# A change to a kernel

A Trainium2 kernel in raw Bass. Each change is traced through the code before it is run; then its result is given, and at the end why.

## The inputs

From the reference program:

~~~python
D_MODEL = 1024
BATCH = 1
SEQ = 256
DEPTH = 2
HEAD_DIM = 64
ATT_WIDTH = D_MODEL // 2
ATT_HEADS = ATT_WIDTH // HEAD_DIM
SG_WIDTH = D_MODEL // 4
SG_GROUPS = 4
SG_GROUP_DIM = SG_WIDTH // SG_GROUPS
CONV_WIDTH = D_MODEL // 4
MIX_WIDTH = ATT_WIDTH + SG_WIDTH + CONV_WIDTH
Q_OFF = 0
K_OFF = Q_OFF + ATT_WIDTH
V_OFF = K_OFF + ATT_WIDTH
SGU_OFF = V_OFF + ATT_WIDTH
SGV_OFF = SGU_OFF + SG_WIDTH
CA_OFF = SGV_OFF + SG_WIDTH
CG_OFF = CA_OFF + CONV_WIDTH
IN_COLS = CG_OFF + CONV_WIDTH
MOBA_BLOCK = 256
MOBA_TOPK = 3
Q_CHUNK = 128
SG_CHUNK = 128
CONV_TAPS = 31
ROPE_THETA = 10000.0
N_EXPERTS = 16
N_EXPERT_GROUPS = 4
EXPERTS_PER_GROUP = N_EXPERTS // N_EXPERT_GROUPS
TOP_K = 2
D_EXPERT = D_MODEL // 2
LN_EPS = 1e-5
NEG = -1e30
DEEPNORM_ALPHA = (2.0 * DEPTH) ** 0.25
DEEPNORM_BETA = (8.0 * DEPTH) ** -0.25
kernel_name = "hymba_moba_gmlp_conformer_grouped_moe"
_drawn_inputs = setup_inputs
def setup_inputs(seed: int = 0) -> dict:
    key = jax.random.key(seed)
    ks = jax.random.split(key, 24)
    f32 = jnp.float32
    nrm = lambda k, shape, sc: jax.random.normal(k, shape, f32) * sc
    gain = lambda k, shape: 1.0 + 0.02 * jax.random.normal(k, shape, f32)
    return {
        "x": jax.random.normal(ks[0], (BATCH, SEQ, D_MODEL), f32),
        "ln_in_g": gain(ks[1], (D_MODEL,)),
        "ln_in_b": nrm(ks[2], (D_MODEL,), 0.02),
        "w_in": nrm(ks[3], (DEPTH, D_MODEL, IN_COLS), D_MODEL ** -0.5),
        "w_out": nrm(ks[4], (DEPTH, MIX_WIDTH, D_MODEL), MIX_WIDTH ** -0.5 * DEEPNORM_BETA),
        "sg_ln_g": gain(ks[5], (DEPTH, SG_WIDTH)),
        "sg_ln_b": nrm(ks[6], (DEPTH, SG_WIDTH), 0.02),
        "sg_w": nrm(ks[7], (DEPTH, SG_GROUPS, SG_CHUNK, SG_CHUNK), SG_CHUNK ** -0.5),
        "sg_b": gain(ks[8], (DEPTH, SG_GROUPS, SG_CHUNK)),
        "conv_w": nrm(ks[9], (DEPTH, CONV_TAPS, CONV_WIDTH), CONV_TAPS ** -0.5),
        "conv_b": nrm(ks[10], (DEPTH, CONV_WIDTH), 0.02),
        "conv_ln_g": gain(ks[11], (DEPTH, CONV_WIDTH)),
        "conv_ln_b": nrm(ks[12], (DEPTH, CONV_WIDTH), 0.02),
        "ln_mix_g": gain(ks[13], (DEPTH, D_MODEL)),
        "ln_mix_b": nrm(ks[14], (DEPTH, D_MODEL), 0.02),
        "w_router": nrm(ks[15], (D_MODEL, N_EXPERTS), D_MODEL ** -0.5),
        "router_bias": nrm(ks[16], (N_EXPERTS,), 0.01),
        "w_gate": nrm(ks[17], (DEPTH, N_EXPERTS, D_MODEL, D_EXPERT), D_MODEL ** -0.5),
        "w_up": nrm(ks[18], (DEPTH, N_EXPERTS, D_MODEL, D_EXPERT), D_MODEL ** -0.5),
        "w_down": nrm(ks[19], (DEPTH, N_EXPERTS, D_EXPERT, D_MODEL), D_EXPERT ** -0.5 * DEEPNORM_BETA),
        "ln_ffn_g": gain(ks[20], (DEPTH, D_MODEL)),
        "ln_ffn_b": nrm(ks[21], (DEPTH, D_MODEL), 0.02),
    }
def setup_inputs(seed=0):
    import zlib
    import numpy as np
    out = dict(_drawn_inputs(seed))
    spreads = {}
    factors = {'sg_ln_g': 14.596,
     'sg_ln_b': 17.202,
     'sg_b': 4.627,
     'conv_b': 3.012,
     'conv_ln_g': 4.413,
     'conv_ln_b': 8.0}
    for name, (base, spread) in spreads.items():
        noise = np.random.default_rng([zlib.crc32(name.encode()), seed]).standard_normal(out[name].shape)
        drawn = base * np.exp(spread * noise) if base else spread * noise
        out[name] = __import__('jax').numpy.asarray(drawn.astype(out[name].dtype))
    for name, factor in factors.items():
        out[name] = (out[name] * factor).astype(out[name].dtype)
    return out
~~~

## The kernel

This version passes the check below. Parts that the changes do not touch are left out, as marked.

~~~python
import math
from contextlib import ExitStack
import numpy as np
import concourse.bass as bass
from concourse import mybir
ALU = mybir.AluOpType
ACT = mybir.ActivationFunctionType
AX_X = mybir.AxisListType.X
AX_XY = mybir.AxisListType.XY
F32 = mybir.dt.float32
BF16 = mybir.dt.bfloat16
I32 = mybir.dt.int32
F32R = mybir.dt.float32r
P = 128
SEQ = 256
TB = SEQ // P
D = 1024
KC = D // P
DEPTH = 2
HD = 64
# ... lines 21 to 28 left out
EXPERTS = 16
EGROUPS = 4
PER_GROUP = EXPERTS // EGROUPS
DE = 512
FC = DE // P
PAIRS = EXPERTS // 2
SLOTS = 64
# ... lines 36 to 40 left out
BANK = 512
STRIP = 32
UNIT = 4096
RING = 9
MORE_RING = 8
SLABS = 5 + 2
PAIR_UNITS = 6
LAYER_UNITS = SLABS + PAIR_UNITS * PAIRS
SLAB_COLS = [2048, 0, 512, 1536, 1024]
GROUP = 4
# ... lines 51 to 60 stand in the diff
T_WRT = 0
T_COS = T_WRT + KC * STRIP
T_SIN, T_IOTA, T_TIE, T_ID, T_FOLD = T_COS + 64, T_COS + 128, T_COS + 192, T_COS + 208, T_COS + 336
COL_NORMS = 2 * DEPTH
T_COL = T_FOLD + EXPERTS
T_TAPS = T_COL + COL_NORMS * 2 * KC
# ... lines 67 to 78 left out
def small_table(ln_in_g, ln_in_b, conv_w, conv_b, sg_b, ln_mix_g, ln_mix_b, w_router, router_bias, ln_ffn_g, ln_ffn_b):
    t = np.zeros((P, T_COLS), np.float32)
    half = HD // 2
# ... lines 82 to 93 left out
    norms = [(ln_in_g, ln_in_b)]
# ... lines 95 to 121 left out
        pairs = units[l, SLABS:].reshape(PAIRS, PAIR_UNITS, P, UNIT)
# ... lines 123 to 127 left out
def trunk(nc, x, units, small_cols, order_cols, ln_rows, branch_rows, sgw_cols, out):
    with ExitStack() as ctx:
        def sb(name, shape, dt=F32):
            return ctx.enter_context(nc.sbuf_tensor(name, [P] + shape, dt))
        def sem(name):
            return ctx.enter_context(nc.semaphore(name))
        bank = [ctx.enter_context(nc.psum_tensor(f"bank{i}", [P, BANK], F32)) for i in range(8)]
# ... lines 135 to 137 left out
        acc = h
        mix = sb("mix", [TB, D])
        mix_at = nc.sbuf_base - 4 * TB * D
        normal = mix
        xT_area = sb("xT_area", [KC * SEQ])
        xT = xT_area[:, :].rearrange("p (c t) -> p c t", c=KC)
# ... lines 144 to 154 left out
        ln_par = sb("ln_par", [2, D])
# ... lines 156 to 165 left out
        col_par = loaded[:, T_COL:T_TAPS].rearrange("p (n i c) -> p n i c", n=COL_NORMS, i=2)
# ... lines 167 to 174 left out
        stats = sb("stats", [TB, 2, 6])
        mv = sb("mv", [TB, 2])
# ... lines 177 to 179 left out
        rstd = sb("rstd", [n_ln])
# ... lines 181 to 190 left out
        slot_gate = sb("slot_gate", [2])
# ... lines 192 to 203 left out
        hidT = area_b[:, 1536:2048].rearrange("p (c s) -> p c s", c=FC)
        unread = area_b[:, 2464:2720]
        orders = area_b[:, 0:3 * P]
# ... lines 207 to 227 left out
        in_hi = [nc.alloc_sbuf_tensor_at(f"in_hi{i}", [P, BANK], F32R, offset=at) for i, at in enumerate(in_hi_at)]
        in_after = [max((j + 1 for j in range(i) if in_hi_at[j] == at), default=0) for i, at in enumerate(in_hi_at)]
        in_slots = sorted({(l * LAYER_UNITS + 1 + n) % RING for l in range(DEPTH) for n in range(4)})
        in_lo = {at: nc.alloc_sbuf_tensor_at(f"in_lo{at}", [P, UNIT], F32R, offset=ring_at + 4 * UNIT * at) for at in in_slots}
        xe = nc.alloc_sbuf_tensor_at("xe", [P, KC, GROUP * P], F32, offset=xT_at)
        pick = nc.alloc_sbuf_tensor_at("pick", [P, TB, GROUP * P], F32R, offset=area_a_at + 8192)
        back = nc.alloc_sbuf_tensor_at("back", [P, TB, P], F32R, offset=area_b_at + 1024)
# ... lines 235 to 240 stand in the diff
        fold = loaded[:, T_FOLD:T_FOLD + EXPERTS]
        tie = loaded[:, T_TIE:T_TIE + 16].rearrange("p (i j) -> p i j", i=4)
# ... lines 243 to 245 left out
        par_in = sem("par_in")
        out_done = sem("out_done")
        landed = [sem(f"landed{i}") for i in range(RING)]
        first_half_in = sem("first_half_in")
        used = sem("used")
        casts = sem("casts")
        pool_const = sem("pool_const")
        sgw_in = sem("sgw_in")
        sgw_masked = sem("sgw_masked")
# ... lines 255 to 260 stand in the diff
        ln_rstd = sem("ln_rstd")
        tr_pe = sem("tr_pe")
        tr_act = sem("tr_act")
        tr_dve = sem("tr_dve")
        sig_ready = sem("sig_ready")
        gain_step = sem("gain_step")
# ... lines 267 to 311 left out
        rows_kept = sem("rows_kept")
# ... lines 313 to 315 left out
        class Pass:
            def __init__(self, name, used_sem, landed_sems, unit0, used0, pair0, rounds):
# ... lines 318 to 324 left out
                self.used = used_sem
# ... lines 326 to 332 left out
        passes = []
        for l in range(DEPTH):
            m = Pass("main", used, landed, l * LAYER_UNITS + SLABS, l * LAYER_UNITS + SLABS, l * PAIRS, 1)
            m.s = main_sems
            more_used = sem(f"more{l}_used")
            more_landed = [sem(f"more{l}_landed{i}") for i in range(MORE_RING)]
            o = Pass("more", more_used, more_landed, 0, MORE_RING, 0, ROUNDS - 1)
# ... lines 340 to 345 stand in the diff
            pe.wait_ge(landed[n % RING], 16 * (n // RING + 1))
        def bcast_row(ap1d, n):
# ... lines 348 to 350 left out
        def _(sp):
            for b in range(TB):
                sp.dma_start(h[:, b, :], x[0, b * P:(b + 1) * P, :]).then_inc(x_in[b], 16)
            sp.dma_start(loaded, small_cols).then_inc(table_in, 16)
            def load_slab(l, i, n):
                if n >= RING:
                    sp.wait_ge(used, n - RING + 1)
                src = units[l, i]
# ... lines 359 to 363 left out
            def load_pairs(l, ps, pairs, rnd, it):
                for j in range(pairs):
                    for u in range(PAIR_UNITS):
                        k = PAIR_UNITS * j + u
                        turn = rnd * (ITERS * GROUP * PAIR_UNITS) + it * (GROUP * PAIR_UNITS)
# ... lines 369 to 372 left out
                        at = (ps.unit0 + k) % ps.ring
                        if ps.main:
                            src = units[l, SLABS + k]
                        else:
                            src = units[l, bass.ds(it * (GROUP * PAIR_UNITS) + (SLABS + k), 1)].rearrange("o p n -> p (o n)")
                        sp.dma_start(ring[:, at, :], src).then_inc(ps.landed[at], 16)
            for l in range(DEPTH):
                main, more = passes[l]
                for i in range(SLABS):
                    load_slab(l, i, l * LAYER_UNITS + i)
                    if l == 0 and i == 1:
                        sp.dma_start(orders, order_cols).then_inc(small_in, 16)
                load_pairs(l, main, PAIRS, 0, 0)
                if l == DEPTH - 1:
                    sp.wait_ge(h_ready, 2 * TB * DEPTH)
                    sp.dma_start(ln_par[:, :, :].rearrange("p i n -> p (i n)"), bcast_row(ln_rows[2 * DEPTH], 2 * D)).then_inc(par_in, 16)
                sp.wait_ge(routed, l + 1)
                n = sp.value_load(fullest[0:1, l:l + 1], min_val=0, max_val=SEQ)
                with sp.If(n > SLOTS):
                    sp.wait_ge(used, (l + 1) * LAYER_UNITS)
                    sp.sem_inc(more.used, MORE_RING)
                    with sp.Fori(0, ROUNDS - 1) as rnd:
                        with sp.Fori(0, ITERS) as it:
                            load_pairs(l, more, GROUP, rnd, it)
# ... lines 397 to 406 stand in the diff
            def keep_clock(at, n):
# ... lines 408 to 415 stand in the diff
                    mm.then_inc(tr_pe, 1)
            def sum_strips():
                for n in range(DEPTH):
                    for c in range(KC):
                        q = c % 4 * STRIP
                        mm = pe.matmul(bank[5][q:q + STRIP, 2 * n:2 * n + 2], w_rt[:, c, :], col_par[:, 2 * n + 1, :, c],
                                       start=c < 4, stop=c >= 4)
                mm.then_inc(shift_pe, 1)
            def sum_rows():
                pe.wait_ge(shift_copied, 1)
                for n in range(DEPTH):
                    for i in range(2):
                        at = (2 * n + i) * EXPERTS
                        mm = pe.matmul(bank[7][:, at:at + EXPERTS], strip_sums[:, n, i:i + 1].to_broadcast([P, P]), fold,
                                       start=True, stop=True)
                mm.then_inc(shift_pe, 1)
# ... lines 432 to 449 left out
            def in_product(l, i, b):
                n, c = i // KC, i % KC
                dst = bank[5] if n == 3 else bank[(0, 2, 6)[n] + b]
                last = b == TB - 1 and c == KC - 1
# ... lines 454 to 473 left out
            def experts(l, ps, pairs, rnd, it):
# ... lines 475 to 477 left out
                def nth(name, j, k=1, per=1):
                    pe.wait_ge(s[name], pairs_before * per + ((ps.pair0 + j) * per + k))
# ... lines 480 to 530 left out
                def gate_up(j):
                    g, at = j // GROUP, (j % GROUP) * P
                    for u in range(4):
# ... lines 534 to 550 left out
                        mm.then_inc(ps.used, 1)
# ... lines 552 to 556 left out
                def down(j):
                    nth("hidT", j)
                    if ps.main and j == 0:
                        wait_xe(0, KC)
                    for n in range(2):
                        w = landed_unit(PAIR_UNITS * j + 4 + n).rearrange("p (k e n) -> p k e n", k=FC, e=2)
                        for k in range(FC):
                            if ps.main and j == pairs - 1 and n == 1 and k == 2:
                                combine(j, (0, 1))
                            for e in range(2):
                                mm = pe.matmul(bank[5 + n][e * SLOTS:(e + 1) * SLOTS, :], hidT[:, k, e * SLOTS:(e + 1) * SLOTS],
                                               w[:, k, e, :], start=k == 0, stop=k == FC - 1)
                        mm.then_inc(ps.used, 1)
                def added(j, k):
                    nth("added", j, k - (2 * l if ps.main else 0), 4)
# ... lines 572 to 583 stand in the diff
                        if banks[k] == COMB_BANKS[k] and k >= 2:
# ... lines 585 to 594 stand in the diff
                    first_pair(n_hi)
                    first_pair(n_lo)
                else:
                    gather(0, range(0, 4))
                for j in range(pairs):
                    if ps.main and j == pairs - 1:
# ... lines 601 to 622 left out
                else:
                    combine(pairs - 1, range(4))
                return fullest_here
            def more_rounds(l):
                with pe.Fori(0, ROUNDS - 1) as rnd:
                    with pe.Fori(0, ITERS) as it:
                        experts(l, passes[l][1], GROUP, rnd, it)
# ... lines 630 to 651 stand in the diff
                        in_product(l, i, b)
                pe.wait_ge(conv_step, CB * TAPS * (l + 1))
                for b in range(TB):
                    for cb in range(CB):
                        mm = pe.transpose(bank[4][:, b * CV + cb * P:b * CV + (cb + 1) * P],
                                          conv[:, cb, b * P:(b + 1) * P], ident)
# ... lines 658 to 671 left out
                for par in range(2):
                    pe.matmul(bank[6 + par][:, :], ident_bf[:, :],
                              mask_bf[:, P:2 * P].unsqueeze(1).to_broadcast([P, 4, P]), start=True, stop=False,
                              skip_group_check=True)
# ... lines 676 to 683 left out
                for i in range(4):
                    pe.matmul(bank[i][:, :].rearrange("p (h k) -> p h k", h=2)[:, :, P:2 * P], ident_bf[:, :],
                              mask_bf[:, P:2 * P].unsqueeze(1).to_broadcast([P, 2, P]), start=True, stop=False,
                              skip_group_check=True)
# ... lines 688 to 787 left out
            keep_clock(5, KEEP_START)
            pe.wait_ge(table_in, 16)
            sum_strips()
            layers_from(0)
        @block.scalar
# ... lines 793 to 810 stand in the diff
                n = l * LAYER_UNITS + 1 + i // KC
                if i % KC == 0:
# ... lines 813 to 815 left out
                if i == 3 * KC:
                    act.wait_ge(used, l * LAYER_UNITS + 1)
# ... lines 818 to 829 left out
            def half_turned(l, b, half):
                act.wait_ge(tr_pe, 4 * (3 * l + 2) + 2 * b + half + 1)
                act.activation(xT[:, 4 * half:4 * half + 4, b * P:(b + 1) * P],
                               bank[2 * b + half][:, :].rearrange("p (c t) -> p c t", c=4), ACT.Copy).then_inc(tr_act, 1)
            def strips_out(l, b):
                act.wait_ge(strips_pe, TB * l + b + 1)
                act.activation(part_logits[:, b, :], bank[4 + 2 * b][:, 0:P], ACT.Copy).then_inc(strips_copied, 1)
            def x_high(l):
                for half in range(2):
                    for b in range(TB):
                        act.wait_ge(tr_pe, 4 * (3 * l + 1) + TB * half + b + 1)
                        act.activation(x_hi[:, 4 * half:4 * half + 4, b * P:(b + 1) * P],
# ... lines 842 to 848 stand in the diff
                pairs_before = rnd * PAIRS + it * GROUP
                groups_before = rnd * ITERS + it
                units_before = pairs_before * PAIR_UNITS
                def nth(name, j, k=1, per=1):
                    act.wait_ge(s[name], pairs_before * per + ((ps.pair0 + j) * per + k))
                def tokens(g, chunks, cols):
                    at = slice(0, P) if cols == P else slice(P, GROUP * P) if cols < GROUP * P else slice(0, GROUP * P)
                    for c in chunks:
                        done = (l * ps.chunks + (0 if cols == P else (g + 1) * KC) if ps.main else g * KC)
                        act.wait_ge(s["gathered"], groups_before * ps.chunks + (done + (c // 2 * 2 + 2 if cols == P else c + 1)))
                        if cols == P:
                            src = bank[FIRST_BANKS[c // 2]][:, c % 2 * P:(c % 2 + 1) * P]
                        elif cols < GROUP * P:
                            src = bank[REST_BANKS[c % 4]][:, 0:cols]
                        else:
                            src = bank[c % 2][:, :]
                        act.activation(xe[:, c, at], src, ACT.Identity,
                                       scale=col_par[:, 2 * l + 1, 0, c:c + 1], bias=col_par[:, 2 * l + 1, 1, c:c + 1])\
                           .then_inc(s["xe"], 1)
                for j in range(pairs):
# ... lines 869 to 875 left out
                    act.activation(unread, bank[j % 2][:, 0:SEQ], ACT.Copy, accum_out=slot_gate[:, j % 2:j % 2 + 1])\
                       .then_inc(s["slot_gate"], 1)
                    if ps.main and j == 0:
                        tokens(0, range(4, KC), 3 * P)
                    nth("slot_gate", j)
                    if ps.main and j == 0:
# ... lines 882 to 887 stand in the diff
            act.wait_ge(table_in, 16)
            act.wait_ge(shift_pe, 1)
# ... lines 890 to 896 stand in the diff
                    act.activation(router_rows[:, :, :, :],
                                   bank[7][:, 0:2 * DEPTH * EXPERTS].rearrange("p (l i e) -> p l i e", l=DEPTH, i=2),
                                   ACT.Copy).then_inc(shift_copied, 1)
                for i in range(IN_AHEAD[l]):
                    in_w_high(l, i)
                act.wait_ge(used, l * LAYER_UNITS + 1)
# ... lines 903 to 924 left out
                for qb in range(TB):
                    act.wait_ge(max_ready, TB * l + qb + 1)
                    for hd in range(HEADS):
                        if qb == 0:
                            src, dst = bank[6 + hd % 2][:, (hd // 2) * P:(hd // 2 + 1) * P], prob0[:, hd, :]
                        else:
                            src = bank[2 * (hd // 4) + hd % 2][:, (hd // 2 % 2) * SEQ:(hd // 2 % 2 + 1) * SEQ]
# ... lines 932 to 970 left out
        def _(pool):
            norms = [0]
            def inverse_deviations(n):
                for _ in range(n):
                    i = norms[0]
                    norms[0] += 1
                    pool.wait_ge(ln_var, i + 1)
                    pool.tensor_tensor(rstd[:, i:i + 1], var_eps[:, i:i + 1], half_neg[:, :], ALU.pow)\
                        .then_inc(ln_rstd, 1)
            pool.memset(half_neg[:, :], -0.5).then_inc(pool_const, 1)
            pool.memset(ones_bf[:, :], 1.0).then_inc(pool_const, 1)
# ... lines 982 to 990 stand in the diff
                pool.tensor_tensor(h[:, b, :], h[:, b, :], ln_par[:, 1, :], ALU.add).then_inc(h_ready, 1)
            def router_weights(n):
                pool.tensor_tensor(w_rt_gain[:, n, :, :], w_rt,
                                   col_par[:, 2 * n + 1, 0, :].unsqueeze(2).to_broadcast([P, KC, STRIP]),
                                   ALU.mult).then_inc(w_rt_scaled, 1)
            def in_w_low(l, i):
                pool.wait_ge(in_hi_ready, IN_DONE[l] + i + 1)
                at, cols = (l * LAYER_UNITS + 1 + i // KC) % RING, slice(i % KC * BANK, (i % KC + 1) * BANK)
                pool.tensor_tensor(in_lo[at][:, cols], ring[:, at, cols], in_hi[i][:, :].bitcast(F32),
                                  ALU.subtract).then_inc(in_lo_ready, 1)
# ... lines 1001 to 1008 left out
            for l in range(DEPTH):
# ... lines 1010 to 1023 left out
                                   pattern=[[0, GROUPS], [1, P]], channel_multiplier=-1).then_inc(sgw_masked, 1)
                inverse_deviations(TB)
# ... lines 1026 to 1032 stand in the diff
                if l < DEPTH - 1:
# ... lines 1034 to 1039 stand in the diff
            def mark(ins):
                steps[0] += 1
                ins.then_inc(dve_step, 1)
                return steps[0]
            def step(ins):
                dve.wait_ge(dve_step, mark(ins))
            norms = [0]
            def norm_stats(src, b, width):
                parts = max(1, width // BANK)
# ... lines 1049 to 1053 left out
            def norm_variance(b, parts):
                i = norms[0]
                norms[0] += 1
                step(dve.bn_aggr(mv[:, b, :], stats[:, b, 0:parts, :]))
                dve.tensor_scalar(var_eps[:, i:i + 1], mv[:, b, 1:2], EPS, None, ALU.add).then_inc(ln_var, 1)
                return i
            def norm_apply(i, src, dst, b, gain, shift, signal):
                step(dve.scalar_tensor_tensor(out=dst, in0=src, scalar=mv[:, b, 0:1], in1=gain,
                                              op0=ALU.subtract, op1=ALU.mult))
                dve.wait_ge(ln_rstd, i + 1)
                dve.scalar_tensor_tensor(out=dst, in0=dst, scalar=rstd[:, i:i + 1], in1=shift,
                                         op0=ALU.mult, op1=ALU.add).then_inc(signal, 1)
            def norm_center(i, src, b):
# ... lines 1067 to 1072 stand in the diff
                    norm_apply(i[b], src(b), dst(b), b, gain, shift, signal)
            def half_turned(l, b):
# ... lines 1075 to 1087 stand in the diff
                    for half in range(2):
                        x = slice(4 * half, 4 * half + 4), slice(b * P, (b + 1) * P)
                        ins = dve.tensor_tensor(xi_lo[l][:, x[0], x[1]], xT[:, x[0], x[1]],
                                                xi_hi[l][:, x[0], x[1]].bitcast(F32), ALU.subtract)
                    ins.then_inc(xi_lo_ready, 1)
            def w_low(l, i):
                dve.wait_ge(w_hi_ready, 2 * KC * l + i + 1)
                w, c = w_split[i % SPLITS], OUT_CHUNKS[i % KC]
                dve.tensor_tensor(w[:, 1, :], unit_at(l * LAYER_UNITS + 5 + i // KC)[:, c * BANK:(c + 1) * BANK],
                                  w[:, 0, :].bitcast(F32), ALU.subtract).then_inc(w_lo_ready, 1)
            def x_low(l):
                for half in range(2):
                    dve.wait_ge(tr_pe, 4 * (3 * l + 1) + 3 + half)
# ... lines 1101 to 1112 left out
            def residual(l, b, n):
                half = h[:, b, n * BANK:(n + 1) * BANK]
# ... lines 1115 to 1127 left out
            def rotary_products(l, i):
                for b in range(TB):
# ... lines 1130 to 1132 left out
                    for t0, dst in ((T_COS, by_cos[b]), (T_SIN, by_sin[b])):
                        angle = loaded[:, t0 + b * 32:t0 + (b + 1) * 32].unsqueeze(1).to_broadcast([P, 16, 32])
                        ins = dve.tensor_tensor(dst.rearrange("p (h d) -> p h d", d=HD // 2), src, angle, ALU.mult)
                    ins.then_inc(rot_products, 1)
            def routing(l):
# ... lines 1138 to 1180 left out
                for b in range(TB):
                    ins = dve.scalar_tensor_tensor(out=slot[:, b, :], in0=bank[5][:, b * 16:(b + 1) * 16], scalar=1.0,
# ... lines 1183 to 1207 left out
            def experts(l, ps, pairs, rnd, it):
# ... lines 1209 to 1212 left out
                def nth(name, j, k=1, per=1):
                    dve.wait_ge(s[name], pairs_before * per + ((ps.pair0 + j) * per + k))
# ... lines 1215 to 1253 left out
                for j in range(pairs):
                    nth("silu", j)
                    dve.wait_ge(ps.used, units_before + (ps.used0 + PAIR_UNITS * j + 4))
                    dve.tensor_tensor(hid, silu, bank[3][:, :], ALU.mult).then_inc(s["hid"], 1)
# ... lines 1258 to 1262 left out
                    dve.tensor_copy(hidT, bank[2][:, :].rearrange("p (c s) -> p c s", c=FC)).then_inc(s["hidT"], 1)
                    if j:
                        add_back(j - 1, (2, 3))
                    nth("slot_gate", j)
                    dve.tensor_scalar(back[:, :, :], bank[j % 2][:, 0:SEQ].rearrange("p (b t) -> p b t", b=TB), 0.0, None,
                                      ALU.is_gt).then_inc(s["back"], 1)
                    if j + 1 < pairs:
                        if (j + 1) % GROUP == 0:
# ... lines 1271 to 1276 stand in the diff
                                                 scalar=slot_gate[:, j % 2:j % 2 + 1], in1=y_hi[:, half].bitcast(F32),
                                                 op0=ALU.mult, op1=ALU.subtract).then_inc(s["y_lo"], 1)
# ... lines 1279 to 1304 stand in the diff
                    dve.wait_ge(small_in, 16)
                    dve.tensor_copy(before_bf[:, :], orders[:, 0:P]).then_inc(casts, 1)
                    dve.tensor_copy(ident_bf[:, :], ident).then_inc(casts, 1)
# ... lines 1308 to 1314 left out
                for k in range(TAPS):
                    for cb in range(CB):
                        n = CB * k + cb
                        tap = tapsT[:, cb, l * TAPS + k:l * TAPS + k + 1]
                        src = glu[:, cb, k:k + SEQ]
# ... lines 1320 to 1322 left out
                        else:
                            dve.wait_ge(conv_step, CB * TAPS * l + n - 1)
                            ins = dve.scalar_tensor_tensor(out=(conv if k == TAPS - 1 else sums)[:, cb, :], in0=src, scalar=tap,
# ... lines 1326 to 1351 left out
                for b in range(TB):
                    for g in range(GROUPS):
                        ins = dve.scalar_tensor_tensor(
# ... lines 1355 to 1382 left out
                norm_center(i1, h[:, 1, :], 1)
                if l == 0:
                    dve.wait_ge(shift_copied, 2)
                router_scores(l, 0, i0)
                router_scores(l, 1, i1)
# ... lines 1388 to 1416 stand in the diff
    for l in range(DEPTH):
        rows += [ln_mix_g[l], ln_mix_b[l], ln_ffn_g[l], ln_ffn_b[l]]
# ... lines 1419 to 1428 left out
def kernel(**inputs):
# ... lines 1430 to 1433 left out
    for name, a in layouts(**{name: np.asarray(a) for name, a in inputs.items()}).items():
        a = np.ascontiguousarray(a)
        arrays[f"in_{name}"] = a
        args.append(nc.dram_tensor(f"in_{name}", a.shape, mybir.dt.from_np(a.dtype), kind="ExternalInput").ap())
    args.append(nc.dram_tensor("out_0", (1, SEQ, D), F32, kind="ExternalOutput").ap())
# ... lines 1439 to 1441 left out
~~~

## The check

Each version is built for the chip and then run in the instruction-level simulator with its race detector on. The run must end, and the outputs must be finite and agree with the reference within bounds. A version can fail by a data race, a semaphore race, a deadlock, NaN or inf, wrong values, a read of memory that it has not written, or a refusal by the build. The simulator fills memory that was never written with NaN and refuses most reads of bytes that still belong to an earlier tile. The race detector takes semaphore waits and drains, with what follows from them, as order. Queue order serves between TensorE's matmuls and transposes, except in the row-tile case below; on another engine it does not order a compute instruction's write after an earlier compute instruction's read, whatever the distance. It also counts as data races, when nothing orders them, two engines on one PSUM bank and 32-partition quadrant, reads included; two matmuls from different row tiles of one tiling mode into one bank and quadrant; and two Pool instructions in which different Q7 cores both read or both write the same 16 partitions, the cores being counted from each operand's start partition. A wait on an engine's compute instruction covers its earlier compute instructions. Most reads of SBUF or PSUM bytes last written under another tensor's name are refused, padding included.

## Change 1, to the kernel above

~~~diff
--- before.py
+++ after.py
@@ -51,10 +51,13 @@
 TURNS = GROUP * PAIR_UNITS // MORE_RING
 ITERS = PAIRS // GROUP
 assert GROUP * PAIR_UNITS % MORE_RING == 0
-KEEP_START, KEEP_ROUTER, KEEP_SLOTS, KEEP_TURN = 14, 18, 6, 12
+KEEP_START, KEEP_ROUTER, KEEP_SLOTS, KEEP_TURN = 14, 18, 6, 8
 FIRST_BANKS = (0, 1, 4, 6)
 REST_BANKS = (1, 4, 7, 6)
 GATHERS = {"main": (3 * KC, 3 * TB), "more": (KC, TB)}
+ACT_COLUMNS = ((0, 0), (0, 1), (1, 0), (1, 1), (0, 2), (1, 2), (0, 3), (1, 3))
+DVE_COLUMNS = ((0, 4), (0, 5), (0, 6), (1, 4), (1, 5), (0, 7), (1, 6), (1, 7))
+SLAB_CHUNKS = (0, 1, 4, 5, 2, 6, 3, 7)
 COMB_BANKS, LAST_COMB_BANKS = (7, 4, 7, 4), (7, 4, 2, 3)
 TURNED = 4 * TB
 TR_ACT, TR_DVE = TURNED + 3, TURNED + 1
@@ -235,6 +238,7 @@
         n_hi = nc.alloc_sbuf_tensor_at("n_hi", [P, TB, D], F32R, offset=uv_at)
         n_lo = nc.alloc_sbuf_tensor_at("n_lo", [P, TB, D], F32R, offset=uv_at + 4 * TB * D)
         y_hi = nc.alloc_sbuf_tensor_at("y_hi", [P, D], F32R, offset=mix_at)
+        y_last = mix[:, 0, BANK:D]
         y_lo = nc.alloc_sbuf_tensor_at("y_lo", [P, D], F32R, offset=mix_at + 4 * D)
         ident = loaded[:, T_ID:T_ID + P]
         iota = loaded[:, T_IOTA:T_IOTA + SLOTS]
@@ -255,6 +259,8 @@
         rows_in = sem("rows_in")
         pads_ready = sem("pads_ready")
         norm_ready = sem("norm_ready")
+        input_ready = sem("input_ready")
+        pool_result = sem("pool_result")
         h_ready = sem("h_ready")
         result_ready = sem("result_ready")
         ln_var = sem("ln_var")
@@ -340,6 +346,8 @@
             o.s = moe_sems(f"more{l}")
             o.s["renumber"] = sem(f"more{l}_renumber")
             passes.append((m, o))
+        def columns_made(columns, b, c=None):
+            return 1 + max(i for i, (b1, c1) in enumerate(columns) if b1 == b and c in (None, c1))
         def unit_at(n):
             return ring[:, n % RING, :]
         def wait_unit(pe, n):
@@ -397,10 +405,10 @@
                     sp.wait_ge(more.used, MORE_RING + (ROUNDS - 1) * PAIRS * PAIR_UNITS)
             sp.wait_ge(result_ready, 1)
             sp.dma_start(out[0, 0:P, :], h[:, 0, :]).then_inc(out_done, 16)
-            for n in range(2):
-                half = slice(n * BANK, (n + 1) * BANK)
-                sp.wait_ge(result_ready, n + 2)
-                sp.dma_start(out[0, P:2 * P, half], h[:, 1, half]).then_inc(out_done, 16)
+            sp.wait_ge(pool_result, 1)
+            sp.dma_start(out[0, P:2 * P, 0:BANK], h[:, 1, 0:BANK]).then_inc(out_done, 16)
+            sp.wait_ge(result_ready, 2)
+            sp.dma_start(out[0, P:2 * P, BANK:D], h[:, 1, BANK:D]).then_inc(out_done, 16)
             sp.wait_ge(out_done, 16 * 3)
         @block.tensor
         def _(pe):
@@ -408,8 +416,10 @@
                 for _ in range(n):
                     pe.matmul(bank[at][:, :], ones_bf[:, :], ones_bf[:, :].unsqueeze(1).to_broadcast([P, 4, P]),
                               start=True, stop=True)
-            def turn(src, b):
+            def turn(src, b, ready=None):
                 for half in range(2):
+                    if ready is not None:
+                        pe.wait_ge(input_ready, ready + half + 1)
                     dst = bank[2 * b + half]
                     for c in range(4):
                         mm = pe.transpose(dst[:, c * P:(c + 1) * P], src[:, b, (4 * half + c) * P:(4 * half + c + 1) * P], ident)
@@ -572,12 +582,22 @@
                 def add_rows(j):
                     added(j - 1, 4)
                     for b in range(TB):
-                        pe.matmul(bank[LAST_COMB_BANKS[2 + b]][:, :], ident, acc[:, b, BANK:D], start=True, stop=False)
+                        pe.matmul(bank[LAST_COMB_BANKS[2 + b]][:, :], ident, acc[:, b, BANK:D], start=True, stop=False,
+                              skip_group_check=True)
                 def combine(j, parts):
                     for k in parts:
                         n, b = k // 2, k % 2
                         if k == 0:
                             nth("back", j)
+                        if ps.main and j == pairs - 1 and n == 1:
+                            for half in range(2):
+                                if b == 0:
+                                    nth(("y_hi", "y_lo")[half], j, 2, 2)
+                                at = slice(half * SEQ, (half + 1) * SEQ)
+                                mm = pe.matmul(bank[LAST_COMB_BANKS[k]][:, at], back[:, b, :].bitcast(F32), y_last[:, at],
+                                               start=False, stop=half == 1, skip_group_check=True)
+                            mm.then_inc(s["comb"], 1)
+                            continue
                         if b == 0:
                             nth("y_lo", j, n + 1, 2)
                         banks = LAST_COMB_BANKS if ps.main and j == pairs - 1 else COMB_BANKS
@@ -585,10 +605,9 @@
                             added(j, k - 1)
                         elif k < 2 and j:
                             added(j - 1, k + 3)
-                        rows_in_bank = ps.main and j == pairs - 1 and n == 1
                         for part in (y_hi, y_lo):
                             mm = pe.matmul(bank[banks[k]][:, :], back[:, b, :], part[:, n * BANK:(n + 1) * BANK],
-                                           start=part is y_hi and not rows_in_bank, stop=part is y_lo)
+                                           start=part is y_hi, stop=part is y_lo)
                         mm.then_inc(s["comb"], 1)
                 fullest_here = None
                 if ps.main:
@@ -630,22 +649,22 @@
             def layer(l):
                 u0 = l * LAYER_UNITS
                 for b in range(TB):
-                    pe.wait_ge(norm_ready, 2 * TB * l + b + 1)
-                    turn(normal, b)
-                if l == 0:
-                    sum_rows()
+                    turn(normal, b, 2 * TB * l + 2 * b)
                 w = unit_at(u0).rearrange("p (h c n) -> p h c n", h=2, c=KC)
                 for k in (2, 3, 0, 1):
                     if l == 0 and k == 2:
                         pe.wait_ge(first_half_in, 16)
                     elif k == (2, 0)[l == 0]:
                         wait_unit(pe, u0)
-                    for n in range(KC):
-                        c = n // 2 + 4 * (n % 2)
-                        if k == 2:
-                            pe.wait_ge((tr_act, tr_dve)[n % 2], (TR_ACT, TR_DVE)[n % 2] * l + 4 * (TB - 1) + n // 2 + 1)
+                    for n, c in enumerate(SLAB_CHUNKS):
+                        if k == 2 and c < 4:
+                            pe.wait_ge(tr_act, TR_ACT * l + columns_made(ACT_COLUMNS, TB - 1, c))
+                        elif k == 2:
+                            pe.wait_ge(tr_dve, TR_DVE * l + columns_made(DVE_COLUMNS, TB - 1, c))
                         mm = pe.matmul(bank[4 + k // 2][:, (k % 2) * SEQ:(k % 2 + 1) * SEQ],
                                        w[:, 1 - k // 2, c, (k % 2) * P:(k % 2 + 1) * P], xT[:, c, :], start=n == 0, stop=n == KC - 1)
+                    if l == 0 and k == 2:
+                        sum_rows()
                 mm.then_inc(used, 1)
                 for i in range(3 * KC):
                     for b in range(TB):
@@ -793,18 +812,16 @@
         def _(act):
             def load_ln_rows(i):
                 act.dma_start(ln_par[:, :, :].rearrange("p i n -> p (i n)"), bcast_row(ln_rows[i], 2 * D)).then_inc(par_in, 16)
-            def scaled_columns(stage, norm, parts):
-                for b, half in parts:
-                    act.wait_ge(tr_pe, 4 * stage + 2 * b + half + 1)
-                    for i in range(4):
-                        c = 4 * half + i
-                        act.activation(xT[:, c, b * P:(b + 1) * P], bank[2 * b + half][:, i * P:(i + 1) * P],
-                                       ACT.Identity, scale=col_par[:, norm, 0, c:c + 1],
-                                       bias=col_par[:, norm, 1, c:c + 1]).then_inc(tr_act, 1)
+            def scaled_columns(l):
+                for b, c in ACT_COLUMNS:
+                    act.wait_ge(tr_pe, 12 * l + 2 * b + 1)
+                    act.activation(xT[:, c, b * P:(b + 1) * P], bank[2 * b][:, c * P:(c + 1) * P],
+                                   ACT.Identity, scale=col_par[:, 2 * l, 0, c:c + 1],
+                                   bias=col_par[:, 2 * l, 1, c:c + 1]).then_inc(tr_act, 1)
             def in_x_high(l):
                 for b in range(TB):
-                    act.wait_ge(tr_dve, TR_DVE * l + 4 * (b + 1))
-                    act.wait_ge(tr_act, TR_ACT * l + 4 * (b + 1))
+                    act.wait_ge(tr_dve, TR_DVE * l + columns_made(DVE_COLUMNS, b))
+                    act.wait_ge(tr_act, TR_ACT * l + columns_made(ACT_COLUMNS, b))
                     act.activation(xi_hi[l][:, :, b * P:(b + 1) * P], xT[:, :, b * P:(b + 1) * P], ACT.Copy)\
                        .then_inc(xi_hi_ready, 1)
             def in_w_high(l, i):
@@ -842,7 +859,7 @@
                                        bank[(5 + 2 * b, b)[half]][:, :].rearrange("p (c t) -> p c t", c=4), ACT.Copy)\
                            .then_inc(x_hi_ready, 1)
             def normal_high(l, b):
-                act.wait_ge(norm_ready, 2 * TB * l + TB + b + 1)
+                act.wait_ge(norm_ready, TB * l + b + 1)
                 act.activation(n_hi[:, b, :], normal[:, b, :], ACT.Copy).then_inc(n_hi_ready, 1)
             def experts(l, ps, pairs, rnd, it):
                 s = ps.s
@@ -882,6 +899,10 @@
                         act.wait_ge(h_ready, 2 * TB * (l + 1))
                     for n in range(2):
                         act.wait_ge(ps.used, units_before + (ps.used0 + PAIR_UNITS * j + 5 + n))
+                        if ps.main and j == pairs - 1 and n == 1:
+                            act.activation(y_last[:, 0:SEQ], bank[6][:, 0:SEQ], ACT.Copy,
+                                           scale=slot_gate[:, j % 2:j % 2 + 1]).then_inc(s["y_hi"], 1)
+                            continue
                         act.activation(y_hi[:, n * BANK:(n + 1) * BANK], bank[5 + n][:, :], ACT.Copy,
                                        scale=slot_gate[:, j % 2:j % 2 + 1]).then_inc(s["y_hi"], 1)
             act.preload_act_table(ACT.Identity)
@@ -890,7 +911,7 @@
             act.activation(strip_sums[:, :, :], bank[5][:, 0:2 * DEPTH].rearrange("p (l i) -> p l i", l=DEPTH),
                            ACT.Copy).then_inc(shift_copied, 1)
             for l in range(DEPTH):
-                scaled_columns(3 * l, 2 * l, [(0, 0), (1, 0)])
+                scaled_columns(l)
                 in_x_high(l)
                 if l == 0:
                     act.wait_ge(shift_pe, 2)
@@ -982,9 +1003,9 @@
             pool.wait_ge(pool_const, 2)
             inverse_deviations(TB)
             products = [0]
-            def gain_and_shift(b, first):
-                pool.wait_ge(norm_ready, first + b + 1)
-                pool.wait_ge(par_in, 16 * (first // TB + 1))
+            def gain_and_shift(l, b):
+                pool.wait_ge(norm_ready, TB * l + b + 1)
+                pool.wait_ge(par_in, 16 * (2 * l + 2))
                 pool.tensor_tensor(h[:, b, :], normal[:, b, :], ln_par[:, 0, :], ALU.mult).then_inc(gain_step, 1)
                 products[0] += 1
                 pool.wait_ge(gain_step, products[0])
@@ -1026,7 +1047,7 @@
                 inverse_deviations(TB)
                 pool.wait_ge(n_lo_ready, TB * (l + 1))
                 for b in range(TB):
-                    gain_and_shift(b, 2 * TB * l + TB)
+                    gain_and_shift(l, b)
                 for b in range(TB):
                     pool.wait_ge(h_ready, 2 * TB * l + TB + b + 1)
                     pool.tensor_scalar(acc[:, b, :], h[:, b, :], ALPHA, 1.0, ALU.mult, ALU.mult).then_inc(acc_init, 1)
@@ -1034,6 +1055,17 @@
                     pool.wait_ge(shift_pe, 1)
                     router_weights(l + 1)
                 inverse_deviations(TB)
+            pool.wait_ge(par_in, 16 * (2 * DEPTH + 1))
+            last = norms[0] - 1
+            half = acc[:, 1, 0:BANK]
+            pool.wait_ge(ln_rstd, last + 1)
+            pool.tensor_scalar(half, half, mv[:, 1, 0:1], rstd[:, last:last + 1], ALU.subtract, ALU.mult).then_inc(gain_step, 1)
+            products[0] += 1
+            pool.wait_ge(gain_step, products[0])
+            pool.tensor_tensor(half, half, ln_par[:, 0, 0:BANK], ALU.mult).then_inc(gain_step, 1)
+            products[0] += 1
+            pool.wait_ge(gain_step, products[0])
+            pool.tensor_tensor(half, half, ln_par[:, 1, 0:BANK], ALU.add).then_inc(pool_result, 1)
         @block.vector
         def _(dve):
             steps = [0]
@@ -1067,6 +1099,12 @@
                 dve.wait_ge(ln_rstd, i + 1)
                 dve.tensor_scalar(normal[:, b, :], src, mv[:, b, 0:1], rstd[:, i:i + 1], ALU.subtract, ALU.mult)\
                    .then_inc(norm_ready, 1)
+            def input_center(i, src, b):
+                dve.wait_ge(ln_rstd, i + 1)
+                for half in range(2):
+                    at = slice(half * BANK, (half + 1) * BANK)
+                    dve.tensor_scalar(normal[:, b, at], src[:, at], mv[:, b, 0:1], rstd[:, i:i + 1], ALU.subtract, ALU.mult)\
+                       .then_inc(input_ready, 1)
             def layer_norms(src, dst, gain, shift, width, signal):
                 i = [norm_stats(src(b), b, width) for b in range(TB)]
                 for b in range(TB):
@@ -1075,13 +1113,12 @@
                 dve.wait_ge(tr_pe, 4 * (3 * l + 2) + 2 * b + 2)
                 dve.tensor_copy(xT[:, 4:8, b * P:(b + 1) * P], bank[2 * b + 1][:, :].rearrange("p (c t) -> p c t", c=4))\
                    .then_inc(tr_dve, 1)
-            def scaled_columns(stage, norm):
-                for b in range(TB):
-                    dve.wait_ge(tr_pe, 4 * stage + 2 * b + 2)
-                    for c in range(4):
-                        dve.tensor_scalar(xT[:, 4 + c, b * P:(b + 1) * P], bank[2 * b + 1][:, c * P:(c + 1) * P],
-                                          col_par[:, norm, 0, 4 + c:5 + c], col_par[:, norm, 1, 4 + c:5 + c],
-                                          ALU.mult, ALU.add).then_inc(tr_dve, 1)
+            def scaled_columns(l):
+                for b, c in DVE_COLUMNS:
+                    dve.wait_ge(tr_pe, 12 * l + 2 * b + 2)
+                    dve.tensor_scalar(xT[:, c, b * P:(b + 1) * P], bank[2 * b + 1][:, (c - 4) * P:(c - 3) * P],
+                                      col_par[:, 2 * l, 0, c:c + 1], col_par[:, 2 * l, 1, c:c + 1],
+                                      ALU.mult, ALU.add).then_inc(tr_dve, 1)
             def in_x_low(l):
                 for b in range(TB):
                     dve.wait_ge(xi_hi_ready, TB * l + b + 1)
@@ -1271,6 +1308,12 @@
                             picks((j + 1) // GROUP)
                         weighted_picks(j + 1)
                     for n in range(2):
+                        if ps.main and j == pairs - 1 and n == 1:
+                            dve.wait_ge(ps.used, ps.used0 + PAIR_UNITS * pairs)
+                            nth("slot_gate", j)
+                            dve.tensor_scalar(y_last[:, SEQ:2 * SEQ], bank[6][:, SEQ:2 * SEQ], slot_gate[:, j % 2:j % 2 + 1], None,
+                                              ALU.mult).then_inc(s["y_lo"], 1)
+                            continue
                         nth("y_hi", j, n + 1, 2)
                         half = slice(n * BANK, (n + 1) * BANK)
                         dve.scalar_tensor_tensor(out=y_lo[:, half], in0=bank[5 + n][:, :],
@@ -1279,26 +1322,26 @@
                         if ps.main and j == pairs - 1 and n == 0:
                             add_back(j, (0, 1))
                             sum_stats(j, (0, 1))
-                if ps.main:
-                    for b in range(TB):
-                        nth("comb", pairs - 1, 3 + b, 4)
-                        dve.bn_stats(stats[:, b, 1, :], bank[LAST_COMB_BANKS[2 + b]][:, :]).then_inc(s["stats"], 1)
-                else:
+                if not ps.main:
                     for parts in ((0, 1), (2, 3)):
                         add_back(pairs - 1, parts)
                         sum_stats(pairs - 1, parts)
                     dve.wait_ge(s["stats"], 4 * (rnd * ITERS + it + 1))
                 return fullest_here
+            def last_stats(l, b):
+                main = passes[l][0]
+                dve.wait_ge(main.s["comb"], 4 * PAIRS * (l + 1) - 1 + b)
+                dve.bn_stats(stats[:, b, 1, :], bank[LAST_COMB_BANKS[2 + b]][:, :]).then_inc(main.s["stats"], 1)
             x_norm = []
             for b in range(TB):
                 dve.wait_ge(x_in[b], 16)
                 x_norm.append(norm_stats(h[:, b, :], b, D))
             for b in range(TB):
-                norm_center(x_norm[b], h[:, b, :], b)
+                input_center(x_norm[b], h[:, b, :], b)
             norm = x_norm
             dve.wait_ge(table_in, 16)
             for l in range(DEPTH):
-                scaled_columns(3 * l, 2 * l)
+                scaled_columns(l)
                 keep_means()
                 in_x_low(l)
                 if l == 0:
@@ -1388,29 +1431,35 @@
                 routing(l)
                 main, more = passes[l]
                 n = experts(l, main, PAIRS, 0, 0)
-                with dve.If(n > SLOTS):
+                counts = steps[0], norms[0]
+                with dve.If(n <= SLOTS):
+                    norm = []
+                    for b in range(TB):
+                        last_stats(l, b)
+                        dve.wait_ge(main.s["stats"], 4 * l + 3 + b)
+                        norm.append(norm_variance(b, 2))
+                with dve.Else():
+                    steps[0], norms[0] = counts
+                    for b in range(TB):
+                        last_stats(l, b)
                     dve.wait_ge(rows_kept, TB * (l + 1))
                     with dve.Fori(0, ROUNDS - 1) as rnd:
                         dve.tensor_scalar(slot[:, :, :], slot[:, :, :], -float(SLOTS), None, ALU.add)\
                            .then_inc(more.s["renumber"], 1)
                         with dve.Fori(0, ITERS) as it:
                             experts(l, more, GROUP, rnd, it)
-                dve.wait_ge(main.s["stats"], 4 * (l + 1))
-                norm = [norm_variance(b, 2) for b in range(TB)]
-                dve.wait_ge(rows_kept, TB * (l + 1))
+                    dve.wait_ge(main.s["stats"], 4 * (l + 1))
+                    norm = [norm_variance(b, 2) for b in range(TB)]
                 if l < DEPTH - 1:
                     for b in range(TB):
-                        norm_center(norm[b], acc[:, b, :], b)
+                        dve.wait_ge(rows_kept, TB * l + b + 1)
+                        input_center(norm[b], acc[:, b, :], b)
                 else:
                     dve.wait_ge(par_in, 16 * (2 * l + 3))
+                    dve.wait_ge(rows_kept, TB * (l + 1))
                     norm_apply(norm[0], acc[:, 0, :], h[:, 0, :], 0, ln_par[:, 0, :], ln_par[:, 1, :], result_ready)
-                    step(dve.scalar_tensor_tensor(out=h[:, 1, :], in0=acc[:, 1, :], scalar=mv[:, 1, 0:1], in1=ln_par[:, 0, :],
-                                                  op0=ALU.subtract, op1=ALU.mult))
-                    dve.wait_ge(ln_rstd, norm[1] + 1)
-                    for n in range(2):
-                        half = slice(n * BANK, (n + 1) * BANK)
-                        dve.scalar_tensor_tensor(out=h[:, 1, half], in0=h[:, 1, half], scalar=rstd[:, norm[1]:norm[1] + 1],
-                                                 in1=ln_par[:, 1, half], op0=ALU.mult, op1=ALU.add).then_inc(result_ready, 1)
+                    norm_apply(norm[1], acc[:, 1, BANK:D], h[:, 1, BANK:D], 1, ln_par[:, 0, BANK:D], ln_par[:, 1, BANK:D],
+                               result_ready)
 def layouts(x, ln_in_g, ln_in_b, w_in, w_out, sg_ln_g, sg_ln_b, sg_w, sg_b, conv_w, conv_b, conv_ln_g, conv_ln_b,
             ln_mix_g, ln_mix_b, w_router, router_bias, w_gate, w_up, w_down, ln_ffn_g, ln_ffn_b):
     rows = [ln_in_g, ln_in_b]
~~~

### Trace

1. Hunks in diff order.
 - `KEEP_TURN` becomes 8; column orders `ACT_COLUMNS`, `DVE_COLUMNS`, `SLAB_CHUNKS` are added.
 - `y_last = mix[:, 0, BANK:D]` is a new F32 view over the second half of `y_hi`.
 - Semaphores `input_ready` and `pool_result`, and helper `columns_made`, are added.
 - SP's last stores: `h[:, 1, 0:BANK]` waits on `pool_result`, the other half on `result_ready` 2.
 - PE `turn` waits per half. `combine` for the last main pair, n == 1, uses `back` as F32 and `y_last`. The first slab takes chunks in a new order, and `sum_rows` moves behind k == 2.
 - ACT: `scaled_columns(l)`, `in_x_high` counts, `normal_high` counts, and a half-width `y_last` write from bank 6.
 - Pool: `gain_and_shift` counts and a final norm on half of row block 1.
 - DVE: `input_center`, `scaled_columns(l)`, a half-width `y_last` write from bank 6, `last_stats`, a two-armed `If`, and a shorter last norm.

2. `input_ready`: DVE gives 2 per block, so 4 before layer 0 and 4 more before layer 1. PE waits `ready + half + 1` with `ready = 2 * TB * l + 2 * b`: 1, 2, 3, 4 for l=0 and 5 to 8 for l=1. These match. `norm_ready` now comes only from `norm_center`, 2 per layer; ACT and Pool wait `TB * l + b + 1`, which is 1, 2 and then 3, 4. `par_in` was 16*((4l+2)//2+1) = 16*(2l+2), so that is unchanged. Any `norm_ready` wait in the left-out PE lines cannot be seen.

3. Columns. In the ACT order (1,0),(1,1),(1,2),(1,3) give counts 3, 4, 6, 8, and each (0,c) precedes its (1,c). In the DVE order (1,4),(1,5),(1,6),(1,7) give 4, 5, 7, 8, again after each (0,c). With c = 0,1,4,5,2,6,3,7 every chunk read by PE is covered for both blocks. `in_x_high` for b=0 waits 7 from ACT and 6 from DVE, the last (0,·) entries. Totals stay 8 per layer, agreeing with `TURNED`.

4. Does moving `sum_rows` leave bank 5 unguarded? k = 2 writes bank 5, which ACT reads for `strip_sums`. Formerly PE's `shift_copied` wait came earlier. Now the first k = 2 matmul waits `tr_act` 3; that ACT instruction follows the `strip_sums` copy, so the wait covers it. ACT's wait `shift_pe` 2 comes after `scaled_columns` and `in_x_high`, and PE needs only those columns, so no cycle arises. k = 3 starts in bank 5 after k = 2 has finished accumulating, so the cleared bits do no harm.

5. `y_last` memory. Both halves are written under `mix` before PE reads them under `mix`; PE waits y_hi count 2 for columns 0:256 and y_lo count 2 for columns 256:512. `back` bitcast to F32 with an F32 moving operand is consistent.
 For the write after earlier reads of `y_hi`: DVE read `y_hi[:, 512:1024]` in pair 6 and gave `y_lo`; PE's combine of pair 6 waits on that. DVE's new wait is on PE's last `down`, at 48 units past `used0`. The exact place of combine(6) is in left-out lines, but if it precedes `down(7)` the chain holds.

6. Bank 6 in pair j = 7. `down` writes n = 1 into `bank[5 + n]`, which is bank 6, with all 128 partitions (`e * SLOTS` at 0 and 64). The two readers are:
 - ACT waits `ps.used0 + PAIR_UNITS * j + 5 + n` = used0 + 42 + 6 = used0 + 48, then reads `bank[6][:, 0:SEQ]`, then increments `y_hi`.
 - DVE waits `ps.used0 + PAIR_UNITS * pairs` = used0 + 48, then `nth("slot_gate", j)`, then reads `bank[6][:, SEQ:2 * SEQ]`, then increments `y_lo`.
 One bank holds 512 fp32 columns, so columns 0:256 and 256:512 lie in the same bank on all four quadrants. Is one read ordered after the other?

7. The ordering, followed through. The old path had `nth("y_hi", j, n + 1, 2)` before DVE's read; the new branch does `continue` before that line, so DVE never waits for ACT's n = 1 read. `slot_gate` of pair 7 is given by ACT before its `y_hi` work, so it orders only earlier ACT instructions. `ps.used` is PE's semaphore; its 48th step comes from `down` n = 1 and precedes ACT's read.
 Between its n = 0 work and this read DVE runs `add_back(j, (0, 1))` and `sum_stats`. Their bodies are left out, but the PE work they serve, `combine(j, (0, 1))`, is issued at k == 2 inside `down` n = 1, before ACT can read. In the other direction ACT has no wait on `y_lo` between unit 48 and its read. PE waits for both results only afterwards. No chain joins the two reads.

8. Does read against read matter? The Trainium skill's PSUM page says two engines on one bank and quadrant collide, ScalarE read with VectorE read included, and at disjoint columns too; the check counts it as a data race, reads included. DVE may in practice arrive later, after `add_back`, but nothing enforces that, and duration is not order. The suspicion stands.

9. Remaining places. PE `combine` n = 1: `add_rows` starts banks 2 and 3 with stop=False; halves then accumulate with start=False, and the stop comes on half 1. The sum is acc + back·y, as intended. `comb` still gets 4 per pair: `4 * PAIRS * (l + 1) - 1 + b` is 31 and 32 for l=0.

10. DVE branches: `stats` reaches 4l+2 after `sum_stats`, then 4l+3 and 4l+4 from `last_stats`; the waits match. Both arms call `norm_variance` twice, and `counts` is restored, so `dve_step` agrees after them.

11. Turn of layer 1: banks 0, 1 follow block 0's `rows_kept`, and banks 2, 3 follow block 1's, through `input_ready`. The final Pool half uses `mv` and `rstd` after `ln_rstd`, with `gain_step` waits between its three in-place steps; SP stores that half only after `pool_result`, and DVE's last norm of row block 1 touches only the other half. This closes.

12. Weighing. Counts, column order and new views hold as far as printed. The one fault is met in layer 0's last main pair: ACT and DVE both read bank 6 after the same `used` value with no order between them. It lies on every run's path, as the main pass always executes. The forecast is a data race by PSUM bank conflict.

Verdict before the run: it fails with a data race (chance of passing: 7 in 100).

### Result

The version failed with a data race.

~~~text
PsumBankConflict: PSUM bank conflict (core 0): DVE READ(bank6) and the earlier Activation READ(bank6) both use PSUM bank 6, partitions 0-31, and nothing orders them: the earlier instruction is Activation instruction #157 and engine DVE is only synchronized with Activation instructions through #156.
Prior Instruction I-6908 : ACT Activation wait:S[used]>=55 out=[dt.float32@mix_set+512:[[2048, 128], [1, 256]]] in=[dt.float32@bank6_set:[[512, 128], [1, 256]], 0, dt.float32@slot_gate_set+1:[[2, 128], [1, 1]], 0] func=ActivationFunctionType.Copy  update:S[moe_y_hi]++1
Current Instruction I-8300 : DVE TensorScalarPtr wait:S[moe_slot_gate]>=8 out=[dt.float32@mix_set+768:[[2048, 128], [1, 256]]] in=[dt.float32@bank6_set+256:[[512, 128], [1, 256]], dt.float32@slot_gate_set+1:[[2, 128], [1, 1]]] op0=AluOpType.mult reverse0=False op1=AluOpType.bypass reverse1=False apply_transpose=False is_tensor_scalar_addr=False is_scalar_tensor_tensor=False is_tensor_tensor_scan=False negate_second_output=False  update:S[moe_y_lo]++1
~~~

## Trying a fix

Steps 6 to 8 found this fault: Activation #157 waits `used` 55, DVE waits only `slot_gate` 8, and DVE is ordered only through Activation #156. A repair must make DVE's half wait for the second `y_hi` of pair 7; splitting columns cannot separate the engines.

~~~diff
--- before.py
+++ after.py
@@ -1310,6 +1310,5 @@
                     for n in range(2):
                         if ps.main and j == pairs - 1 and n == 1:
-                            dve.wait_ge(ps.used, ps.used0 + PAIR_UNITS * pairs)
-                            nth("slot_gate", j)
+                            nth("y_hi", j, 2, 2)
                             dve.tensor_scalar(y_last[:, SEQ:2 * SEQ], bank[6][:, SEQ:2 * SEQ], slot_gate[:, j % 2:j % 2 + 1], None,
                                               ALU.mult).then_inc(s["y_lo"], 1)
~~~

In layer 0 DVE now waits `y_hi` 16, given by ACT's read of bank 6, which itself waited `used` 55 and follows `slot_gate`, so both replaced waits are covered. ACT does not need DVE's second `y_lo` of pair 7 before that read, so no cycle arises, and all increments stay. The remaining risk is a hidden second fault in the last norm, in either arm of the `If` or at left-out waits on `norm_ready`; a pass is likelier. Chance of passing: 84 in 100.

The patched version passed the check.

The run confirms that waiting for ACT's second `y_hi` of the last main pair removes the conflict and that the check found no second fault behind it; the patched version was not run on a chip. Before the patch DVE did not wait only for `slot_gate` 8: `dve.wait_ge(ps.used, ps.used0 + PAIR_UNITS * pairs)` made it wait for `used` 55 too, which is PE's count and does not cover ACT's read. Nor was a wait on the second `y_hi` the only possible repair: an order the other way round, or the two halves in separate banks, would also keep the reads apart. The patch cures the fault with the order that one shared bank needs. It gives up the overlap of the two half-width reads of bank 6, while each engine still evacuates its own half. The change's other hunks were not tested alone.

## Why change 1 failed

The deciding rule, in the check and the Trainium skill's PSUM page, is that two engines may not share a bank and quadrant unordered, reads and disjoint columns included. Before the change, `nth("y_hi", j, n + 1, 2)` ordered DVE behind ACT's read.

A chip would be harmed if the reads overlap: the page reports ScalarE-read with VectorE-read raising `PSUM_COLLISION` on 20 of 20 executes, mostly with wrong data. This kernel on a chip: not run.

The trace in hindsight. The trace's forecast was right, and steps 7 and 8 decided it.

Step 5 (place of `combine` for pair 6), part of step 7 (bodies of `add_back` and `sum_stats`) and step 11 (where `rows_kept` rises) rested on left-out lines. The patched version keeps the column orders, the `input_ready` counts, the two `If` arms and Pool's final half, so the simulator's check raised no objection to them on the paths that the run took; it says nothing of an arm that was not taken, and it settles nothing about a chip.

To carry over. When one PSUM bank's evacuation is split between ACT and DVE, look for an order between the two reads, whichever comes first, or for separate banks or quadrants; unordered reads of disjoint columns in one bank and quadrant can still collide, and an early `continue` may drop the wait that ordered them.
